# Hybrid layer: gated recurrence, gated linear attention and memory cross-attention

A Trainium2 kernel in Tile, and a series of changes to it. Each change is traced through the code, then its result is given.

The kernel walks the sequence in blocks of 1024 tokens (two units of 512) and, per block, through groups of output channels: `Lru` (gated recurrence with a short convolution), `Xa` (attention over a memory) and `GlaV`/`GlaG`/`GlaQ` (gated linear attention). Each unit issues its projection matmuls as three products of high and low halves into PSUM tag `acc`; most of the rest of its work sits in generators that `tick()` advances between projections, so ScalarE, VectorE and GpSimd work overlaps with the matmuls. Carried state lives in `halo`, `hst` and `s_st`, gated results go to DRAM through `store_y`, and after `p1.close()` a second phase multiplies them by `w_out`, adds `x` and normalises. Semaphores are generated from the recorded reads and writes of each tile. Buffer reuse is governed by the slots of each pool tag: a slot passes on only when every access to its earlier tile is done.

## The inputs

The reference program's inputs, by name, type and shape:

~~~text
x: float32 [1, 4096, 1024]
mem: float32 [1, 256, 1024]
norm_g: float32 [1, 1024]
mem_norm_g: float32 [1, 1024]
w_in: float32 [1, 1024, 4624]
conv_w: float32 [1, 4, 1024]
conv_b: float32 [1, 1024]
lru_w_a: float32 [1, 8, 128, 128]
lru_b_a: float32 [1, 8, 128]
lru_w_i: float32 [1, 8, 128, 128]
lru_b_i: float32 [1, 8, 128]
lru_lambda: float32 [1, 1024]
gla_w_g2: float32 [1, 16, 256]
gla_b_g: float32 [1, 256]
gla_norm_g: float32 [1, 512]
w_mem_kv: float32 [1, 1024, 1024]
w_out: float32 [1, 2048, 1024]
final_norm_g: float32 [1024]
~~~

## The kernel

This version passes the check below.

~~~python
import math
from contextlib import ExitStack
import concourse.bass as bass
import concourse.tile as tile
from concourse import bass_utils, mybir
from concourse.masks import make_identity, make_upper_triangular
from concourse._compat import with_exitstack
F32 = mybir.dt.float32
F32R = mybir.dt.float32r
BF16 = mybir.dt.bfloat16
U32 = mybir.dt.uint32
AF = mybir.ActivationFunctionType
ALU = mybir.AluOpType
AX = mybir.AxisListType
PSUM = bass.MemoryType.PSUM
DRAM = bass.MemoryType.DRAM
P = 128
D = 1024
KT = 8
UNIT = 512
NU = 2
BLK = UNIT * NU
NSUB = BLK // P
EPS = 1e-6
LW = 1152
C_CW, C_CB, C_BA, C_BI, C_LAM, C_BG, C_GN = 0, 32, 40, 48, 56, 64, 66
NPRM = 70
@with_exitstack
def hybrid_layer(ctx: ExitStack, tc: tile.TileContext, x, mem, norm_g, mem_norm_g, final_g,
                 w_lru, w_oth, w_glr, w_g2, w_mem, w_out, prm, out):
    nc = tc.nc
    T = x.shape[0]
    nblk = T // BLK
    ntb = T // P
    dram = ctx.enter_context(tc.tile_pool(name="dram", bufs=1, space=DRAM))
    y_ds = [dram.tile([NSUB, P, 16, P], F32, name=f"y_d{b}", tag=f"y_d{b}") for b in range(nblk)]
    ps = ctx.enter_context(tc.tile_pool(name="ps", bufs=4, space=PSUM))
    cst = ctx.enter_context(tc.tile_pool(name="cst", bufs=1))
    small = ctx.enter_context(tc.tile_pool(name="small", bufs=4))
    def acc(name):
        return ps.tile([P, 512], F32, tag="acc", name=name)
    def aux(name):
        return ps.tile([P, 512], F32, tag="aux", name=name)
    ident = cst.tile([P, P], F32, name="ident")
    make_identity(nc, ident)
    mhalf = cst.tile([P, 4], F32, name="mhalf")
    nc.gpsimd.memset(mhalf, -0.5)
    prm_sb = cst.tile([P, NPRM], F32, name="prm_sb")
    nc.sync.dma_start(out=prm_sb, in_=prm)
    def col(c, n=1):
        return prm_sb[:, c:c + n]
    def rstd_of(ss, n, cols, tag):
        ms = small.tile([P, cols], F32, tag=tag + "m", name=tag + "m")
        nc.gpsimd.tensor_scalar(out=ms, in0=ss, scalar1=1.0 / n, scalar2=EPS, op0=ALU.mult, op1=ALU.add)
        r = small.tile([P, cols], F32, tag=tag + "r", name=tag + "r")
        nc.gpsimd.tensor_tensor(out=r, in0=ms, in1=mhalf[:, :cols], op=ALU.pow)
        return r
    def mm3(o, w_hi, w_lo, r_hi, r_lo, start, stop):
        nc.tensor.matmul(o, w_hi, r_hi, start=start, stop=False)
        nc.tensor.matmul(o, w_hi, r_lo, start=False, stop=False)
        nc.tensor.matmul(o, w_lo, r_hi, start=False, stop=stop)
    hp = ctx.enter_context(tc.tile_pool(name="hp", bufs=2))
    p1 = ExitStack()
    c1 = p1.enter_context(tc.tile_pool(name="c1", bufs=1))
    xp = p1.enter_context(tc.tile_pool(name="xp", bufs=2))
    wp = p1.enter_context(tc.tile_pool(name="wp", bufs=2))
    wk = p1.enter_context(tc.tile_pool(name="wk", bufs=2))
    wk1 = p1.enter_context(tc.tile_pool(name="wk1", bufs=1))
    active = []
    def tick():
        for g in list(active):
            if next(g, None) is None:
                active.remove(g)
    def spawn(g):
        active.append(g)
    def big(tag, dt=F32):
        return wk.tile([P, BLK], dt, tag=tag, name=tag)
    def one(tag, dt=F32, w=512):
        return wk1.tile([P, w], dt, tag=tag, name=tag)
    def prep_load(src, tok, g_b):
        xt = xp.tile([P, D], F32, tag="x", name="xt")
        nc.sync.dma_start(out=xt, in_=src[tok * P:(tok + 1) * P, :])
        junk = wk.tile([P, D], BF16, tag="t2", name="junk")
        ss = small.tile([P, 1], F32, tag="xss", name="xss")
        nc.scalar.activation(out=junk, in_=xt, func=AF.Square, accum_out=ss)
        r = rstd_of(ss, D, 1, "x")
        nc.vector.scalar_tensor_tensor(out=xt, in0=xt, scalar=r, in1=g_b, op0=ALU.mult, op1=ALU.mult)
        return xt
    def prep_tr(xt, hh, hl, c):
        for half in range(2):
            pt = aux("pt").rearrange("p (k t) -> p k t", k=4)
            for k in range(4):
                kt = half * 4 + k
                nc.tensor.transpose(out=pt[:, k, :], in_=xt[:, kt * P:(kt + 1) * P], identity=ident)
            dst = (slice(None), slice(half * 4, half * 4 + 4), slice(c * P, (c + 1) * P))
            nc.scalar.copy(out=hh[dst], in_=pt)
            nc.vector.tensor_tensor(out=hl[dst], in0=pt, in1=hh.bitcast(F32)[dst], op=ALU.subtract)
    def h_tiles():
        hh = hp.tile([P, KT, UNIT], F32R, tag="hh", name="hh")
        hl = hp.tile([P, KT, UNIT], F32R, tag="hl", name="hl")
        return hh, hl
    def load_group(srcs, width):
        hi = wp.tile([P, 2, LW], F32R, tag="whi", name="whi")
        lo = wp.tile([P, 2, LW], F32R, tag="wlo", name="wlo")
        for i, s in enumerate(srcs):
            raw = wp.tile([P, LW], F32, tag="raw", name="raw")
            nc.sync.dma_start(out=raw[:, :width], in_=s)
            nc.scalar.copy(out=hi[:, i, :width], in_=raw[:, :width])
            nc.vector.tensor_tensor(out=lo[:, i, :width], in0=raw[:, :width],
                                    in1=hi.bitcast(F32)[:, i, :width], op=ALU.subtract)
        return hi, lo
    def proj(o, wg, i, h, n=UNIT):
        hi, lo = wg
        hh, hl = h
        for kt in range(KT):
            s = slice(kt * P, (kt + 1) * P)
            mm3(o, hi[:, i, s], lo[:, i, s], hh[:, kt, :n], hl[:, kt, :n], kt == 0, kt == KT - 1)
    ng_b = c1.tile([P, D], F32, name="ng_b")
    nc.sync.dma_start(out=ng_b, in_=norm_g.partition_broadcast(P))
    cmask = c1.tile([P, P], F32, name="cmask")
    make_upper_triangular(nc, cmask)
    ones = c1.tile([P, P], F32, name="ones")
    nc.gpsimd.memset(ones, 1.0)
    attm = []
    for i in range(4):
        t = c1.tile([P, 2, P], F32, name=f"attm{i}")
        nc.gpsimd.memset(t, 0.0)
        attm.append(t)
    qzt = []
    for i in range(2):
        t = c1.tile([P, 4, 2, P], F32, name=f"qz{i}")
        nc.gpsimd.memset(t, 0.0)
        qzt.append(t)
    halo = cst.tile([P, 8, 3], F32, name="halo")
    nc.gpsimd.memset(halo, 0.0)
    hst = cst.tile([P, 8], F32, name="hst")
    nc.gpsimd.memset(hst, 0.0)
    s_st = []
    for p in range(2):
        t = c1.tile([P, P], F32, name=f"s_st{p}")
        nc.gpsimd.memset(t, 0.0)
        s_st.append(t)
    lam = col(C_LAM, 8)
    sc = cst.tile([P, 8, 8], F32, name="sc")
    e_ = sc[:, 0, :]
    nc.scalar.activation(out=e_, in_=lam, func=AF.Abs)
    nc.scalar.activation(out=e_, in_=e_, func=AF.Exp, scale=-1.0)
    d_ = sc[:, 1, :]
    nc.vector.tensor_scalar(out=d_, in0=e_, scalar1=2.0, scalar2=None, op0=ALU.add)
    nc.vector.reciprocal(out=d_, in_=d_)
    s_ = sc[:, 2, :]
    nc.vector.tensor_tensor(out=s_, in0=e_, in1=d_, op=ALU.mult)
    s2_ = sc[:, 3, :]
    nc.vector.tensor_tensor(out=s2_, in0=s_, in1=s_, op=ALU.mult)
    q_ = sc[:, 4, :]
    nc.vector.tensor_scalar(out=q_, in0=s2_, scalar1=1.0 / 19, scalar2=1.0 / 17, op0=ALU.mult, op1=ALU.add)
    for n in (15, 13, 11, 9, 7, 5, 3, 1):
        nc.vector.tensor_tensor(out=q_, in0=q_, in1=s2_, op=ALU.mult)
        nc.vector.tensor_scalar(out=q_, in0=q_, scalar1=1.0 / n, scalar2=None, op0=ALU.add)
    nc.vector.tensor_tensor(out=q_, in0=q_, in1=s_, op=ALU.mult)
    m_ = sc[:, 5, :]
    nc.vector.tensor_scalar(out=m_, in0=lam, scalar1=-1.0, scalar2=0.0, op0=ALU.mult, op1=ALU.max)
    c8 = cst.tile([P, 8], F32, name="c8")
    nc.vector.scalar_tensor_tensor(out=c8, in0=q_, scalar=2.0, in1=m_, op0=ALU.mult, op1=ALU.add)
    nc.vector.tensor_scalar(out=c8, in0=c8, scalar1=8.0, scalar2=None, op0=ALU.mult)
    c8n = cst.tile([P, 8], F32, name="c8n")
    nc.vector.tensor_scalar(out=c8n, in0=c8, scalar1=-1.0, scalar2=None, op0=ALU.mult)
    nbg = c1.tile([P, 2], F32, name="nbg")
    nc.vector.tensor_scalar(out=nbg, in0=col(C_BG, 2), scalar1=-1.0, scalar2=None, op0=ALU.mult)
    glr_raw = wk1.tile([P, KT, 16], F32, tag="uhi", name="glr_raw")
    nc.sync.dma_start(out=glr_raw, in_=w_glr)
    wglr = c1.tile([P, KT, 3, 2, 16], F32R, name="wglr")
    for r in range(3):
        nc.scalar.copy(out=wglr[:, :, r, 0, :], in_=glr_raw)
    for r in range(3):
        nc.vector.tensor_tensor(out=wglr[:, :, r, 1, :], in0=glr_raw,
                                in1=wglr.bitcast(F32)[:, :, r, 0, :], op=ALU.subtract)
    w2raw = wk1.tile([96, 256], F32, tag="ulo", name="w2raw")
    nc.sync.dma_start(out=w2raw, in_=w_g2)
    w2 = c1.tile([96, 256], F32R, name="w2")
    nc.scalar.copy(out=w2, in_=w2raw)
    nc.vector.tensor_tensor(out=w2[32:64, :], in0=w2raw[32:64, :], in1=w2.bitcast(F32)[32:64, :], op=ALU.subtract)
    km_hi = c1.tile([P, 4, 256], F32R, name="km_hi")
    km_lo = c1.tile([P, 4, 256], F32R, name="km_lo")
    vm_hi = c1.tile([P, 2, 512], F32R, name="vm_hi")
    vm_lo = c1.tile([P, 2, 512], F32R, name="vm_lo")
    def usl(u):
        return slice(u * UNIT, (u + 1) * UNIT)
    def prep_gen(src, tok0, hsel, n, g_b, per):
        h = None
        ready = [prep_load(src, tok0 + c, g_b) for c in range(2)]
        yield 1
        for c in range(n):
            if h is None:
                h = h_tiles()
                hsel(h)
            prep_tr(ready[c], h[0], h[1], c)
            if c + 2 < n:
                ready.append(prep_load(src, tok0 + c + 2, g_b))
            if c % per == per - 1:
                yield 1
    def silu_gate(wg, i, h, sg, u):
        g = acc("gate")
        proj(g, wg, i, h)
        def post():
            nc.scalar.activation(out=sg[:, usl(u)], in_=g, func=AF.Sigmoid)
            nc.vector.tensor_tensor(out=sg[:, usl(u)], in0=sg[:, usl(u)], in1=g, op=ALU.mult)
            yield 1
        spawn(post())
    def store_y(b, ct, y):
        nc.sync.dma_start(out=y_ds[b][:, :, ct, :].rearrange("s p t -> p s t"),
                          in_=y.rearrange("p (s t) -> p s t", t=P))
    class Group:
        def __init__(self, b, j, wg):
            self.b, self.j, self.wg = b, j, wg
            self.setup()
        def setup(self):
            pass
    class Lru(Group):
        def setup(self):
            self.sg = self.rr = None
        def unit(self, u, h):
            wg = self.wg
            o = acc("u")
            proj(o, wg, 0, h)
            spawn(self.post(u, o))
            yield 1
            if self.sg is None:
                self.sg = big("sg")
            silu_gate(wg, 1, h, self.sg, u)
            yield 1
        def post(self, u, o):
            b, j, (hi, lo) = self.b, self.j, self.wg
            uc = wk.tile([P, UNIT], F32, tag="uc", name="uc")
            nc.scalar.activation(out=uc, in_=o, func=AF.Identity, scale=col(C_CW + 24 + j), bias=col(C_CB + j))
            for d in range(1, 4):
                w = col(C_CW + (3 - d) * 8 + j)
                nc.vector.scalar_tensor_tensor(out=uc[:, d:UNIT], in0=o[:, 0:UNIT - d], scalar=w,
                                               in1=uc[:, d:UNIT], op0=ALU.mult, op1=ALU.add)
                nc.vector.scalar_tensor_tensor(out=uc[:, 0:d], in0=halo[:, j, 3 - d:3], scalar=w,
                                               in1=uc[:, 0:d], op0=ALU.mult, op1=ALU.add)
            nc.vector.tensor_copy(out=halo[:, j, :], in_=o[:, UNIT - 3:UNIT])
            uhi, ulo = one("uhi", F32R), one("ulo", F32R)
            nc.scalar.copy(out=uhi, in_=uc)
            nc.vector.tensor_tensor(out=ulo, in0=uc, in1=uhi.bitcast(F32), op=ALU.subtract)
            yield 1
            yield 1
            if self.rr is None:
                self.rr, self.ii = big("r"), big("i")
            rr, ii, sg = self.rr, self.ii, self.sg
            pr, pi = aux("pr"), aux("pi")
            mm3(pr, hi[:, 0, 1024:1152], lo[:, 0, 1024:1152], uhi, ulo, True, True)
            mm3(pi, hi[:, 1, 1024:1152], lo[:, 1, 1024:1152], uhi, ulo, True, True)
            nc.scalar.activation(out=rr[:, usl(u)], in_=pr, func=AF.Sigmoid, bias=col(C_BA + j))
            nc.scalar.activation(out=ii[:, usl(u)], in_=pi, func=AF.Sigmoid, bias=col(C_BI + j))
            nc.vector.tensor_tensor(out=ii[:, usl(u)], in0=ii[:, usl(u)], in1=uc, op=ALU.mult)
            if u < NU - 1:
                return
            yield 1
            aa = big("a")
            nc.scalar.activation(out=aa, in_=rr, func=AF.Exp, scale=c8n[:, j:j + 1])
            nc.scalar.activation(out=rr, in_=rr, func=AF.Tanh, scale=c8[:, j:j + 1])
            for v in range(NU):
                a2 = wk.tile([P, UNIT], F32, tag="t2", name="a2")
                nc.scalar.activation(out=a2, in_=aa[:, usl(v)], func=AF.Square)
                nc.vector.scalar_tensor_tensor(out=rr[:, usl(v)], in0=a2, scalar=1.0, in1=rr[:, usl(v)],
                                               op0=ALU.add, op1=ALU.mult)
            nc.scalar.activation(out=rr, in_=rr, func=AF.Sqrt)
            nc.vector.tensor_tensor(out=ii, in0=ii, in1=rr, op=ALU.mult)
            nc.vector.tensor_tensor_scan(out=ii, data0=aa, data1=ii, initial=hst[:, j:j + 1],
                                         op0=ALU.mult, op1=ALU.add)
            nc.vector.tensor_copy(out=hst[:, j:j + 1], in_=ii[:, BLK - 1:BLK])
            nc.vector.tensor_tensor(out=ii, in0=ii, in1=sg, op=ALU.mult)
            store_y(b, j, ii)
            yield 1
    class Xa(Group):
        def setup(self):
            self.sg = None
        def unit(self, u, h):
            wg = self.wg
            o = acc("q")
            proj(o, wg, 0, h)
            spawn(self.post(u, o))
            yield 1
            if self.sg is None:
                self.sg = big("sg")
            silu_gate(wg, 1, h, self.sg, u)
            yield 1
        def post(self, u, o):
            j = self.j
            SC = P ** -0.5
            qhi, qlo = one("uhi", F32R), one("ulo", F32R)
            nc.scalar.copy(out=qhi, in_=o)
            nc.vector.tensor_tensor(out=qlo, in0=o, in1=qhi.bitcast(F32), op=ALU.subtract)
            yield 1
            pts = []
            for c2 in range(2):
                sp = aux("sp").rearrange("p (c m) -> p c m", c=2)
                for c in range(2):
                    t = slice((2 * c2 + c) * P, (2 * c2 + c + 1) * P)
                    nc.tensor.matmul(sp[:, c, :], qhi[:, t], km_hi[:, j, :], start=True, stop=False)
                    nc.tensor.matmul(sp[:, c, :], qhi[:, t], km_lo[:, j, :], start=False, stop=False)
                    nc.tensor.matmul(sp[:, c, :], qlo[:, t], km_hi[:, j, :], start=False, stop=True)
                nm = small.tile([P, 2], F32, tag="nm", name="nm")
                nc.vector.tensor_reduce(out=nm, in_=sp, op=ALU.max, axis=AX.X)
                nc.vector.tensor_scalar(out=nm, in0=nm, scalar1=-SC, scalar2=None, op0=ALU.mult)
                pe = wk.tile([P, 2, 256], F32, tag="t2", name="pe")
                sm = small.tile([P, 2], F32, tag="sm", name="sm")
                for c in range(2):
                    nc.scalar.activation(out=pe[:, c, :], in_=sp[:, c, :], func=AF.Exp, scale=SC,
                                         bias=nm[:, c:c + 1], accum_out=sm[:, c:c + 1])
                nc.vector.reciprocal(out=sm, in_=sm)
                for c in range(2):
                    nc.vector.tensor_scalar(out=pe[:, c, :], in0=pe[:, c, :], scalar1=sm[:, c:c + 1],
                                            scalar2=None, op0=ALU.mult)
                pts.append(pe)
            yield 1
            phi = wk.tile([P, 2, UNIT], F32R, tag="r", name="phi")
            plo = wk.tile([P, 2, UNIT], F32R, tag="a", name="plo")
            for m in range(2):
                pt = aux("pT")
                for c in range(4):
                    nc.tensor.transpose(out=pt[:, c * P:(c + 1) * P],
                                        in_=pts[c // 2][:, c % 2, m * P:(m + 1) * P], identity=ident)
                nc.scalar.copy(out=phi[:, m, :], in_=pt)
                nc.vector.tensor_tensor(out=plo[:, m, :], in0=pt, in1=phi.bitcast(F32)[:, m, :], op=ALU.subtract)
            yield 1
            ov = aux("ov")
            d = slice(j * P, (j + 1) * P)
            for m in range(2):
                mm3(ov, vm_hi[:, m, d], vm_lo[:, m, d], phi[:, m, :], plo[:, m, :], m == 0, m == 1)
            sg = self.sg
            nc.vector.tensor_tensor(out=sg[:, usl(u)], in0=ov, in1=sg[:, usl(u)], op=ALU.mult)
            if u == NU - 1:
                store_y(self.b, 12 + j, sg)
            yield 1
    gla = [{}, {}]
    def glr_unit(st, u, h):
        if u == 0:
            st["gr"] = wk1.tile([P, BLK], F32R, tag="glr", name="glr")
        gr = st["gr"]
        o = acc("glr")
        for kt in range(KT):
            w = wglr[:, kt].rearrange("p a b c -> p (a b c)")
            nc.tensor.matmul(o[0:96, :], w, h[0][:, kt, :], start=kt == 0, stop=False)
            nc.tensor.matmul(o[0:96, :], w, h[1][:, kt, :], start=False, stop=kt == KT - 1)
        nc.scalar.copy(out=gr[0:96, usl(u)], in_=o[0:96, :])
        nc.vector.tensor_tensor(out=gr[64:96, usl(u)], in0=o[64:96, :],
                                in1=gr.bitcast(F32)[64:96, usl(u)], op=ALU.subtract)
    class GlaV(Group):
        def setup(self):
            gla[self.j].clear()
            gla[self.j]["v"] = [None, None]
        def unit(self, u, h):
            hi, lo = self.wg
            vt = wk.tile([P, 4, 256], F32, tag="ra"[u], name="v")
            gla[self.j]["v"][u] = vt
            for c2 in range(2):
                o = acc("vp").rearrange("p (c d) -> p c d", c=2)
                for c in range(2):
                    t = slice((2 * c2 + c) * P, (2 * c2 + c + 1) * P)
                    for kt in range(KT):
                        s = slice((kt % 4) * 256, (kt % 4 + 1) * 256)
                        wh, wl = hi[:, kt // 4, s], lo[:, kt // 4, s]
                        hh, hl = h[0][:, kt, t], h[1][:, kt, t]
                        nc.tensor.matmul(o[:, c, :], hh, wh, start=kt == 0, stop=False)
                        nc.tensor.matmul(o[:, c, :], hh, wl, start=False, stop=False)
                        nc.tensor.matmul(o[:, c, :], hl, wh, start=False, stop=kt == KT - 1)
                nc.scalar.copy(out=vt[:, 2 * c2:2 * c2 + 2, :], in_=o)
                yield 1
    class GlaG(Group):
        def setup(self):
            gla[self.j]["sg"] = [None, None]
        def unit(self, u, h):
            sgs = gla[self.j]["sg"]
            for hd in range(2):
                if sgs[hd] is None:
                    sgs[hd] = big("sg")
                silu_gate(self.wg, hd, h, sgs[hd], u)
                yield 1
    def gla_decay(p):
        gr = gla_lr["gr"]
        az, rl = big("r"), big("a")
        for u in range(NU):
            z = aux("z")
            nc.tensor.matmul(z, w2[:, p * P:(p + 1) * P], gr[0:96, usl(u)], start=True, stop=True)
            nc.scalar.activation(out=az[:, usl(u)], in_=z, func=AF.Abs, bias=col(C_BG + p))
            nc.scalar.activation(out=rl[:, usl(u)], in_=z, func=AF.Relu, scale=-1.0, bias=nbg[:, p:p + 1])
        nc.scalar.activation(out=az, in_=az, func=AF.Exp, scale=-1.0)
        nc.scalar.activation(out=az, in_=az, func=AF.Ln, bias=1.0)
        nc.vector.tensor_tensor(out=rl, in0=rl, in1=az, op=ALU.add)
        for s in range(NSUB):
            t = slice(s * P, (s + 1) * P)
            nc.vector.tensor_tensor_scan(out=az[:, t], data0=ones, data1=rl[:, t], initial=0.0,
                                         op0=ALU.mult, op1=ALU.add)
        v3 = lambda t: t.rearrange("p (s t) -> p s t", t=P)
        mid = v3(az)[:, :, 63:64]
        em = small.tile([P, NSUB], F32, tag="em", name="em", bufs=2)
        nc.scalar.activation(out=em.unsqueeze(2), in_=mid, func=AF.Exp, scale=-1.0 / 16)
        nc.vector.tensor_tensor(out=v3(rl), in0=v3(az), in1=mid.broadcast_to([P, NSUB, P]), op=ALU.subtract)
        nc.scalar.activation(out=az, in_=rl, func=AF.Exp, scale=-1.0 / 16)
        nc.scalar.activation(out=rl, in_=rl, func=AF.Exp, scale=1.0 / 16)
        fs = small.tile([P, NSUB], F32, tag="fs", name="fs", bufs=2)
        e2 = v3(az)[:, :, 127:128]
        nc.vector.tensor_tensor(out=fs[:, 0:NSUB - 1].unsqueeze(2), in0=e2[:, 0:NSUB - 1, :],
                                in1=em[:, 1:NSUB].unsqueeze(2), op=ALU.mult)
        nc.vector.tensor_copy(out=fs[:, NSUB - 1:NSUB], in_=e2[:, NSUB - 1, :])
        st = s_st[p]
        nc.vector.tensor_scalar(out=st, in0=st, scalar1=em[:, 0:1], scalar2=None, op0=ALU.mult)
        return az, rl, fs
    class GlaQ(Group):
        def unit(self, u, h):
            g = gla[self.j]
            if "dec" not in g:
                g["dec"] = gla_decay(self.j)
            ep, em_, fs = g["dec"]
            qz = qzt[u]
            o = acc("q")
            proj(o, self.wg, 0, h)
            o3 = o.rearrange("p (s t) -> p s t", t=P)
            ep3 = ep[:, usl(u)].rearrange("p (s t) -> p s t", t=P)
            for hd in range(2):
                r = slice(hd * 64, hd * 64 + 64)
                nc.vector.scalar_tensor_tensor(out=qz[r, :, hd, :], in0=o3[r], scalar=0.125, in1=ep3[r],
                                               op0=ALU.mult, op1=ALU.mult)
            yield 1
            o = acc("k")
            proj(o, self.wg, 1, h)
            spawn(self.post(u, o))
            yield 1
        def post(self, u, o):
            p = self.j
            g = gla[p]
            ep, em_, fs = g["dec"]
            vt, sgs, qz = g["v"][u], g["sg"], qzt[u]
            kd = wk.tile([P, UNIT], F32, tag="uc", name="kd")
            nc.vector.tensor_tensor(out=kd, in0=o, in1=em_[:, usl(u)], op=ALU.mult)
            yield 1
            yield 1
            def att(c2):
                pa = aux("pa").rearrange("p (c a t) -> p c a t", c=2, a=2)
                for c in range(2):
                    s = 2 * c2 + c
                    nc.tensor.matmul(pa[:, c], kd[:, s * P:(s + 1) * P], qz[:, s], start=True, stop=True)
                for c in range(2):
                    nc.vector.copy_predicated(attm[2 * c2 + c],
                                              cmask.bitcast(U32).unsqueeze(1).broadcast_to([P, 2, P]), pa[:, c])
            pk = aux("pk")
            for s in range(4):
                nc.tensor.transpose(out=pk[:, s * P:(s + 1) * P], in_=kd[:, s * P:(s + 1) * P], identity=ident)
            kt_ = wk.tile([P, UNIT], F32, tag="t2", name="ktk")
            nc.scalar.copy(out=kt_, in_=pk)
            att(0)
            yield 1
            att(1)
            pkv = aux("pkv").rearrange("p (s d) -> p s d", d=P)
            for s in range(4):
                for hd in range(2):
                    r = slice(hd * 64, hd * 64 + 64)
                    nc.tensor.matmul(pkv[r, s, :], kt_[:, s * P + hd * 64:s * P + hd * 64 + 64],
                                     vt[:, s, hd * P:(hd + 1) * P], start=True, stop=True)
            sts = [s_st[p]] + [small.tile([P, P], F32, tag="st", name="st", bufs=3) for _ in range(3)]
            def advance(s, dst):
                sub = u * 4 + s
                nc.vector.tensor_tensor(out=dst, in0=sts[s], in1=pkv[:, s, :], op=ALU.add)
                nc.vector.tensor_scalar(out=dst, in0=dst, scalar1=fs[:, sub:sub + 1], scalar2=None, op0=ALU.mult)
            for s in range(3):
                advance(s, sts[s + 1])
            yield 1
            on = big("i").rearrange("p (a d) -> p a d", d=P)
            for c2 in range(2):
                po = aux("po").rearrange("p (a d) -> p a d", d=P)
                for c in range(2):
                    s = 2 * c2 + c
                    for hd in range(2):
                        nc.tensor.matmul(po[:, 2 * c + hd, :], qz[:, s, hd, :], sts[s], start=True, stop=False)
                        nc.tensor.matmul(po[:, 2 * c + hd, :], attm[s][:, hd, :], vt[:, s, hd * P:(hd + 1) * P],
                                         start=False, stop=True)
                if c2 == 0:
                    advance(3, s_st[p])
                sq = wk.tile([P, 4, P], F32, tag="t2", name="sq")
                nc.scalar.activation(out=sq, in_=po, func=AF.Square)
                ss = small.tile([P, 4], F32, tag="oss", name="oss")
                nc.vector.tensor_reduce(out=ss, in_=sq, op=ALU.add, axis=AX.X)
                r = rstd_of(ss, P, 4, "o")
                nc.vector.tensor_tensor(out=on[:, 4 * c2:4 * c2 + 4, :], in0=po, in1=r.unsqueeze(2).broadcast_to([P, 4, P]), op=ALU.mult)
            yield 1
            for hd in range(2):
                pt = aux("pt")
                for s in range(4):
                    nc.tensor.transpose(out=pt[:, s * P:(s + 1) * P], in_=on[:, 2 * s + hd, :],
                                        identity=ident)
                sg = sgs[hd]
                nc.vector.tensor_tensor(out=sg[:, usl(u)], in0=pt, in1=sg[:, usl(u)], op=ALU.mult)
                if u == NU - 1:
                    store_y(self.b, 8 + 2 * p + hd, sg)
            yield 1
    kinds = {"L": Lru, "X": Xa, "V": GlaV, "G": GlaG, "Q": GlaQ}
    def srcs(k, n):
        if k == "L":
            return [w_lru[n, 0], w_lru[n, 1]], LW
        i = 6 + n if k == "X" else 3 * n + "VGQ".index(k)
        return [w_oth[i, 0], w_oth[i, 1]], 1024
    def parse(t):
        return [[(g[0], int(g[1])) for g in e.split("+")] for e in t.split()]
    orders = [parse("V0+G0 Q0 L0 L1 X0 L2 L3 X1 L4 V1 G1 Q1 L5 X2 L6 X3+L7")] * (nblk - 1)
    orders.append(parse("V0+G0 Q0 L0 L1 X0 L2 L3 X1 L4 V1 G1 Q1 X2 L5 X3 L6+L7"))
    flat = [(b, k, n) for b in range(nblk) for e in orders[b] for k, n in e]
    loaded = {}
    gla_lr = {}
    def load_next(i):
        if i < len(flat) and i not in loaded:
            loaded[i] = load_group(*srcs(*flat[i][1:]))
    mg_b = big("sg")
    nc.sync.dma_start(out=mg_b, in_=mem_norm_g.partition_broadcast(P))
    hsel = {}
    mgen = prep_gen(mem, 0, lambda h: hsel.__setitem__("m", h), 2, mg_b, 2)
    for _ in mgen:
        pass
    hm = hsel["m"]
    nc.sync.dma_start(out=ng_b, in_=norm_g.partition_broadcast(P))
    pending_prep = prep_gen(x, 0, lambda h: hsel.__setitem__((0, 0), h), 4, ng_b, 1)
    spawn(pending_prep)
    def mem_post(ct, o):
        if ct < 4:
            nc.scalar.copy(out=km_hi[:, ct, :], in_=o[:, :256])
            nc.vector.tensor_tensor(out=km_lo[:, ct, :], in0=o[:, :256],
                                    in1=km_hi.bitcast(F32)[:, ct, :], op=ALU.subtract)
            return
        j = ct - 4
        vt = one("uhi")
        nc.scalar.copy(out=vt[:, :256], in_=o[:, :256])
        yield 1
        pv = aux("pv").rearrange("p (m d) -> p m d", d=P)
        for m in range(2):
            nc.tensor.transpose(out=pv[:, m, :], in_=vt[:, m * P:(m + 1) * P], identity=ident)
        dst = (slice(None), slice(0, 2), slice(j * P, (j + 1) * P))
        nc.scalar.copy(out=vm_hi[dst], in_=pv[:, 0:2, :])
        nc.vector.tensor_tensor(out=vm_lo[dst], in0=pv[:, 0:2, :], in1=vm_hi.bitcast(F32)[dst],
                                op=ALU.subtract)
        yield 1
    wm = [load_group([w_mem[0], w_mem[1]], 1024)]
    for g in range(4):
        if g < 3:
            wm.append(load_group([w_mem[2 * g + 2], w_mem[2 * g + 3]], 1024))
        else:
            load_next(0)
        for i in range(2):
            o = acc("mkv")
            proj(o[:, :256], wm[g], i, hm, n=256)
            spawn(mem_post(2 * g + i, o))
            tick()
    load_next(1)
    wo = {}
    def wo_split(ct, raw, hi, lo):
        if 8 <= ct < 12:
            gn = col(C_GN + ct - 8)
            nc.scalar.activation(out=hi, in_=raw, func=AF.Copy, scale=gn)
            nc.vector.scalar_tensor_tensor(out=lo, in0=raw, scalar=gn, in1=hi.bitcast(F32),
                                           op0=ALU.mult, op1=ALU.subtract)
        else:
            nc.scalar.copy(out=hi, in_=raw)
            nc.vector.tensor_tensor(out=lo, in0=raw, in1=hi.bitcast(F32), op=ALU.subtract)
        wo[ct] = (hi, lo)
    def wo_gen(cts):
        hi = hp.tile([P, 4, D], F32R, tag="hh", name="wohi")
        lo = hp.tile([P, 4, D], F32R, tag="hl", name="wolo")
        for i, ct in enumerate(cts):
            raw = wp.tile([P, LW], F32, tag="raw", name="raw")
            nc.sync.dma_start(out=raw[:, :D], in_=w_out[ct * P:(ct + 1) * P, :])
            wo_split(ct, raw[:, :D], hi[:, i, :], lo[:, i, :])
            yield 1
    def prep_x(b, u):
        return prep_gen(x, (b * NU + u) * 4, lambda h: hsel.__setitem__((b, u), h), 4, ng_b, 1)
    pos = 0
    for b in range(nblk):
        for ei, e in enumerate(orders[b]):
            last = ei == len(orders[b]) - 1
            if ei == 0:
                while (b, 0) not in hsel or pending_prep in active:
                    tick()
                g1 = prep_x(b, 1)
                next(g1)
                spawn(g1)
            load_next(pos)
            load_next(pos + 1)
            gs = [kinds[k](b, n, loaded.pop(pos + i)) for i, (k, n) in enumerate(e)]
            if last and b + 1 < nblk:
                pending_prep = prep_x(b + 1, 0)
                next(pending_prep)
            for u in range(NU):
                for gi, g in enumerate(gs):
                    if len(gs) > 1 and u == 1 and gi == 1:
                        load_next(pos + 2)
                    if ei == 0 and gi == 0:
                        glr_unit(gla_lr, u, hsel[b, u])
                        tick()
                        if u == 1:
                            gla[0]["dec"] = gla_decay(0)
                    for _ in g.unit(u, hsel[b, u]):
                        tick()
                if last and u == 0:
                    spawn(pending_prep if b + 1 < nblk else wo_gen(range(0, 4)))
            pos += len(gs)
    while active:
        tick()
    p1.close()
    yp = ctx.enter_context(tc.tile_pool(name="yp", bufs=2))
    rp = ctx.enter_context(tc.tile_pool(name="rp", bufs=2))
    w2a = ctx.enter_context(tc.tile_pool(name="w2a", bufs=1))
    w2b = ctx.enter_context(tc.tile_pool(name="w2b", bufs=1))
    fg_b = w2a.tile([P, D], F32, name="fg_b")
    def load_y(tb):
        yr = yp.tile([P, 16, P], F32, tag="yr", name="yr", bufs=1)
        nc.sync.dma_start(out=yr, in_=y_ds[tb // NSUB][tb % NSUB])
        yh = yp.tile([P, 16, P], F32R, tag="yh", name="yh")
        yl = yp.tile([P, 16, P], F32R, tag="yl", name="yl")
        nc.scalar.copy(out=yh, in_=yr)
        nc.vector.tensor_tensor(out=yl, in0=yr, in1=yh.bitcast(F32), op=ALU.subtract)
        xt = rp.tile([P, D], F32, tag="xr", name="xr")
        nc.sync.dma_start(out=xt, in_=x[tb * P:(tb + 1) * P, :])
        return yh, yl, xt, [acc("out"), acc("out")]
    def out_mm(y, ct, n):
        yh, yl, _, o = y
        c = slice(n * 512, (n + 1) * 512)
        hi, lo = wo[ct]
        mm3(o[n], yh[:, ct, :], yl[:, ct, :], hi[:, c], lo[:, c], ct == 0, ct == 15)
    def finish(tb, y):
        _, _, xt, o = y
        for n in range(2):
            c = slice(n * 512, (n + 1) * 512)
            nc.vector.tensor_tensor(out=xt[:, c], in0=xt[:, c], in1=o[n], op=ALU.add)
        junk = rp.tile([P, D], BF16, tag="j2", name="j2")
        ss = small.tile([P, 1], F32, tag="xss", name="fss")
        nc.scalar.activation(out=junk, in_=xt, func=AF.Square, accum_out=ss)
        r = rstd_of(ss, D, 1, "x")
        nc.vector.scalar_tensor_tensor(out=xt, in0=xt, scalar=r, in1=fg_b, op0=ALU.mult, op1=ALU.mult)
        nc.sync.dma_start(out=out[tb * P:(tb + 1) * P, :], in_=xt)
    ys = [load_y(0), load_y(1)]
    for ct in range(16):
        if ct >= 4:
            raw = rp.tile([P, D], F32, tag="wraw", name="wraw", bufs=3)
            nc.sync.dma_start(out=raw, in_=w_out[ct * P:(ct + 1) * P, :])
            if ct == 4:
                hi4 = hp.tile([P, 4, D], F32R, tag="hh", name="wohi")
                lo4 = hp.tile([P, 4, D], F32R, tag="hl", name="wolo")
            if ct < 8:
                hi, lo = hi4[:, ct - 4, :], lo4[:, ct - 4, :]
            else:
                wpool = w2a if ct < 10 else w2b
                hi = wpool.tile([P, D], F32R, name=f"wohi{ct}")
                lo = wpool.tile([P, D], F32R, name=f"wolo{ct}")
            wo_split(ct, raw, hi, lo)
        for y in ys:
            for n in range(2):
                out_mm(y, ct, n)
    nc.sync.dma_start(out=fg_b, in_=final_g.partition_broadcast(P))
    for tb in range(2):
        finish(tb, ys[tb])
    for tb in range(2, ntb):
        y = load_y(tb)
        for n in range(2):
            for ct in range(16):
                out_mm(y, ct, n)
        finish(tb, y)
def _pack(inputs):
    import numpy as np
    a = {k: np.asarray(v) for k, v in inputs.items()}
    w = a["w_in"][0]
    o_u, o_q, o_k, o_v, o_lr, o_xa, o_g = 0, 1024, 1280, 1536, 2048, 2064, 2576
    def ct(mat, c, n=128):
        return mat[:, c:c + n].reshape(8, 128, n).transpose(1, 0, 2).reshape(128, 8 * n)
    wa, wi = a["lru_w_a"][0], a["lru_w_i"][0]
    w_lru = np.stack([np.stack([
        np.concatenate([ct(w, o_u + 128 * j), wa[j]], 1),
        np.concatenate([ct(w, o_g + 128 * j), wi[j]], 1)]) for j in range(8)])
    oth = []
    for p in range(2):
        v = ct(w, o_v + 256 * p, 256)
        oth.append([v[:, :1024], v[:, 1024:]])
        oth.append([ct(w, o_g + 1024 + 256 * p), ct(w, o_g + 1024 + 256 * p + 128)])
        oth.append([ct(w, o_q + 128 * p), ct(w, o_k + 128 * p)])
    for j in range(4):
        oth.append([ct(w, o_xa + 128 * j), ct(w, o_g + 1536 + 128 * j)])
    w_oth = np.stack([np.stack(o) for o in oth])
    w_mem = np.stack([ct(a["w_mem_kv"][0], 128 * c) for c in range(8)])
    w_glr = w[:, o_lr:o_lr + 16].reshape(8, 128, 16).transpose(1, 0, 2)
    w_g2 = np.tile(a["gla_w_g2"][0], (6, 1))
    def chan(v):
        return v.reshape(-1, 128).T
    prm = np.concatenate(
        [chan(a["conv_w"][0][t]) for t in range(4)]
        + [chan(a["conv_b"][0]), chan(a["lru_b_a"][0].reshape(-1)), chan(a["lru_b_i"][0].reshape(-1)),
           chan(a["lru_lambda"][0]), chan(a["gla_b_g"][0]), chan(a["gla_norm_g"][0])], axis=1)
    return {
        "x": a["x"][0], "mem": a["mem"][0], "norm_g": a["norm_g"][0], "mem_norm_g": a["mem_norm_g"][0],
        "final_g": a["final_norm_g"], "w_lru": w_lru, "w_oth": w_oth, "w_glr": w_glr, "w_g2": w_g2,
        "w_mem": w_mem, "w_out": a["w_out"][0], "prm": prm,
    }
def kernel(**inputs):
    import numpy as np
    import concourse.bacc as bacc
    from concourse.bass_utils import run_bass_kernel_spmd
    nc = bacc.Bacc("TRN2", target_bir_lowering=False, num_devices=1)
    arrays, args = {}, []
    for name, v in _pack(inputs).items():
        v = np.ascontiguousarray(v)
        arrays[f"in_{name}"] = v
        args.append(nc.dram_tensor(f"in_{name}", v.shape, mybir.dt.from_np(v.dtype), kind="ExternalInput").ap())
    seq = arrays["in_x"].shape[0]
    args.append(nc.dram_tensor("out_0", (seq, D), F32, kind="ExternalOutput").ap())
    with tile.TileContext(nc) as tc:
        hybrid_layer(tc, *args)
    r = run_bass_kernel_spmd(nc, [arrays], core_ids=[0])
    return r.results[0]["out_0"].reshape(1, seq, D)
~~~

## The check

Each version is built for the chip and then run in the instruction-level simulator with its race detector on. The run must end, and the outputs must be finite and agree with the reference within bounds. A version can fail by a data race (a PSUM bank conflict among them), a semaphore race, a deadlock, NaN or inf, wrong values, a read of memory that it has not written, or a refusal by the build. The simulator fills memory that was never written with NaN and refuses most reads of bytes that still belong to an earlier tile. Tile gives a tile its slot at its first write; tiles of one tag take their slots in the order in which the code first writes them, while other ready work may be reordered; a deadlock over slots is found when the kernel is built.

## Change 1, to the kernel above

~~~diff
--- before.py
+++ after.py
@@ -167,7 +167,7 @@
     nc.vector.tensor_scalar(out=c8n, in0=c8, scalar1=-1.0, scalar2=None, op0=ALU.mult)
     nbg = c1.tile([P, 2], F32, name="nbg")
     nc.vector.tensor_scalar(out=nbg, in0=col(C_BG, 2), scalar1=-1.0, scalar2=None, op0=ALU.mult)
-    glr_raw = wk1.tile([P, KT, 16], F32, tag="uhi", name="glr_raw")
+    glr_raw = wk1.tile([P, KT, 16], F32, tag="uc", name="glr_raw")
     nc.sync.dma_start(out=glr_raw, in_=w_glr)
     wglr = c1.tile([P, KT, 3, 2, 16], F32R, name="wglr")
     for r in range(3):
@@ -175,7 +175,7 @@
     for r in range(3):
         nc.vector.tensor_tensor(out=wglr[:, :, r, 1, :], in0=glr_raw,
                                 in1=wglr.bitcast(F32)[:, :, r, 0, :], op=ALU.subtract)
-    w2raw = wk1.tile([96, 256], F32, tag="ulo", name="w2raw")
+    w2raw = wk1.tile([96, 256], F32, tag="up", name="w2raw")
     nc.sync.dma_start(out=w2raw, in_=w_g2)
     w2 = c1.tile([96, 256], F32R, name="w2")
     nc.scalar.copy(out=w2, in_=w2raw)
~~~

The two setup staging tiles, `glr_raw` and `w2raw`, move within pool `wk1` from tags `uhi` and `ulo` to tags `uc` and `up`, which no other tile of that pool uses. Two things are to be checked: whether all pools open alongside `wk1` fit in a partition of SBUF with its set of slots, and whether tag `uc` in `wk1` is separate from tag `uc` in `wk`.

`wk1` has one slot per tag. `uhi` and `ulo` take 2 KiB each, because `Lru.post` and `Xa.post` still write [P, 512] tiles there, and `glr` takes 4 KiB. `uc` adds KT * 16 * 4 = 512 bytes and `up` adds 256 * 4 = 1 KiB, so the pool asks for 9.5 KiB per partition.

The pools opened earlier stay open beside it. With every tile row padded to 32 bytes they take: `cst` 1.25 KiB, `small` 2.6, `hp` 64, `c1` 38.0, `xp` 8, `wp` 45 and `wk` 40, which is 198.9 KiB. The Trainium skill, page "SBUF — State Buffer", gives 208 KiB usable on trn2 after the descriptor scratch. About 9.1 KiB remain, and 9.5 KiB do not fit.

Slots belong to a pool. The two 2 KiB slots of `uc` in `wk` are already inside its 40 KiB, and `wk1` cannot borrow them, so its `uc` is a separate slot with its own bytes. No other tag shrinks in exchange, and the build cannot place `wk1`.

Verdict: the build refuses it.

Result: the version was refused by the build.

~~~text
ValueError: Not enough space for pool "wk1" with 9.5 kb per partition, max_allocated=0 in MemoryType.SB. There was 8.9375 kb per partition left
  Pool allocated at kernel.py:68
  line 713, in kernel: hybrid_layer(tc, *args)
~~~

## Change 2, to the kernel above

~~~diff
--- before.py
+++ after.py
@@ -411,7 +411,7 @@
     class GlaQ(Group):
         def unit(self, u, h):
             g = gla[self.j]
-            if "dec" not in g:
+            if u == 0:
                 g["dec"] = gla_decay(self.j)
             ep, em_, fs = g["dec"]
             qz = qzt[u]
@@ -501,11 +501,9 @@
             return [w_lru[n, 0], w_lru[n, 1]], LW
         i = 6 + n if k == "X" else 3 * n + "VGQ".index(k)
         return [w_oth[i, 0], w_oth[i, 1]], 1024
-    def parse(t):
-        return [[(g[0], int(g[1])) for g in e.split("+")] for e in t.split()]
-    orders = [parse("V0+G0 Q0 L0 L1 X0 L2 L3 X1 L4 V1 G1 Q1 L5 X2 L6 X3+L7")] * (nblk - 1)
-    orders.append(parse("V0+G0 Q0 L0 L1 X0 L2 L3 X1 L4 V1 G1 Q1 X2 L5 X3 L6+L7"))
-    flat = [(b, k, n) for b in range(nblk) for e in orders[b] for k, n in e]
+    order = "X0+X1 L0 L1 V0 G0 Q0 L2 L3 X2 L4 V1 G1 Q1 X3 L5 L6+L7".split()
+    order = [[(g[0], int(g[1])) for g in e.split("+")] for e in order]
+    flat = [(b, k, n) for b in range(nblk) for e in order for k, n in e]
     loaded = {}
     gla_lr = {}
     def load_next(i):
@@ -574,8 +572,8 @@
         return prep_gen(x, (b * NU + u) * 4, lambda h: hsel.__setitem__((b, u), h), 4, ng_b, 1)
     pos = 0
     for b in range(nblk):
-        for ei, e in enumerate(orders[b]):
-            last = ei == len(orders[b]) - 1
+        for ei, e in enumerate(order):
+            last = ei == len(order) - 1
             if ei == 0:
                 while (b, 0) not in hsel or pending_prep in active:
                     tick()
@@ -592,11 +590,9 @@
                 for gi, g in enumerate(gs):
                     if len(gs) > 1 and u == 1 and gi == 1:
                         load_next(pos + 2)
-                    if ei == 0 and gi == 0:
+                    if ei == 1:
                         glr_unit(gla_lr, u, hsel[b, u])
                         tick()
-                        if u == 1:
-                            gla[0]["dec"] = gla_decay(0)
                     for _ in g.unit(u, hsel[b, u]):
                         tick()
                 if last and u == 0:
@@ -607,9 +603,9 @@
     p1.close()
     yp = ctx.enter_context(tc.tile_pool(name="yp", bufs=2))
     rp = ctx.enter_context(tc.tile_pool(name="rp", bufs=2))
-    w2a = ctx.enter_context(tc.tile_pool(name="w2a", bufs=1))
-    w2b = ctx.enter_context(tc.tile_pool(name="w2b", bufs=1))
-    fg_b = w2a.tile([P, D], F32, name="fg_b")
+    w2p = ctx.enter_context(tc.tile_pool(name="w2p", bufs=1))
+    fg_b = w2p.tile([P, D], F32, name="fg_b")
+    nc.sync.dma_start(out=fg_b, in_=final_g.partition_broadcast(P))
     def load_y(tb):
         yr = yp.tile([P, 16, P], F32, tag="yr", name="yr", bufs=1)
         nc.sync.dma_start(out=yr, in_=y_ds[tb // NSUB][tb % NSUB])
@@ -647,14 +643,12 @@
             if ct < 8:
                 hi, lo = hi4[:, ct - 4, :], lo4[:, ct - 4, :]
             else:
-                wpool = w2a if ct < 10 else w2b
-                hi = wpool.tile([P, D], F32R, name=f"wohi{ct}")
-                lo = wpool.tile([P, D], F32R, name=f"wolo{ct}")
+                hi = w2p.tile([P, D], F32R, name=f"wohi{ct}")
+                lo = w2p.tile([P, D], F32R, name=f"wolo{ct}")
             wo_split(ct, raw, hi, lo)
         for y in ys:
             for n in range(2):
                 out_mm(y, ct, n)
-    nc.sync.dma_start(out=fg_b, in_=final_g.partition_broadcast(P))
     for tb in range(2):
         finish(tb, ys[tb])
     for tb in range(2, ntb):
~~~

The groups run in one new order for every block, with `glr_unit` called at `ei == 1` and `gla_decay` only from `GlaQ.unit` at `u == 0`; `w2a` and `w2b` merge into `w2p`, and `fg_b` loads earlier. Two things are to be checked: whether `glr_unit` has written both halves of `gr` before each `gla_decay` reads them, and whether tags `r`, `a`, `sg` and `t2` free slots in the new order.

Element 1 is `L0`, a single group, so `if ei == 1` calls `glr_unit` once per `u`: `u` = 0 takes a new `gr` and writes columns 0–511, `u` = 1 writes 512–1023. `gla_decay` runs at `u == 0` of `Q0` (element 5) and `Q1` (element 12), so both halves are written before either call reads them. The one `glr` slot is next written in the following block, after `Q1`. Each `s_st[p]` is scaled once per block. The four ticks of `X0+X1` at `u` = 0 run all four `prep_tr` steps of `prep_x(b, 1)`, so `hsel[b, 1]` is complete before `u` = 1 reads it.

At `Q0`, `r` holds the first `v` and `az`, `a` holds the second `v` and `rl`; `L1` finished with its `rr` and `aa` during `V0`. The `rr` of `L2` takes the slot of `az`, last read for `qz`. Its `sg` waits until the second `Q0` post has stored the `G0` gates, and the `Q0` posts use nothing of `L2`'s gate.

In `t2`, the second `pe` of `X3` waits for the later `kt_`, which the `pkv` matmuls release. The `sp` behind that `pe` holds one of four `aux` slots, so `pkv` still gets one and no circle closes.

Verdict: it passes the check.

Result: the version passed the check.

## Change 3, on top of change 2

~~~diff
--- before.py
+++ after.py
@@ -231,19 +231,18 @@
             yield 1
         def post(self, u, o):
             b, j, (hi, lo) = self.b, self.j, self.wg
-            uc = wk.tile([P, UNIT], F32, tag="uc", name="uc")
+            up = one("up", w=515)
+            nc.vector.tensor_copy(out=up[:, 0:3], in_=halo[:, j, :])
+            nc.scalar.copy(out=up[:, 3:515], in_=o)
+            nc.vector.tensor_copy(out=halo[:, j, :], in_=up[:, 512:515])
+            uc = one("uc")
             nc.scalar.activation(out=uc, in_=o, func=AF.Identity, scale=col(C_CW + 24 + j), bias=col(C_CB + j))
-            for d in range(1, 4):
-                w = col(C_CW + (3 - d) * 8 + j)
-                nc.vector.scalar_tensor_tensor(out=uc[:, d:UNIT], in0=o[:, 0:UNIT - d], scalar=w,
-                                               in1=uc[:, d:UNIT], op0=ALU.mult, op1=ALU.add)
-                nc.vector.scalar_tensor_tensor(out=uc[:, 0:d], in0=halo[:, j, 3 - d:3], scalar=w,
-                                               in1=uc[:, 0:d], op0=ALU.mult, op1=ALU.add)
-            nc.vector.tensor_copy(out=halo[:, j, :], in_=o[:, UNIT - 3:UNIT])
+            for t in range(3):
+                nc.vector.scalar_tensor_tensor(out=uc, in0=up[:, t:t + 512], scalar=col(C_CW + t * 8 + j),
+                                               in1=uc, op0=ALU.mult, op1=ALU.add)
             uhi, ulo = one("uhi", F32R), one("ulo", F32R)
             nc.scalar.copy(out=uhi, in_=uc)
             nc.vector.tensor_tensor(out=ulo, in0=uc, in1=uhi.bitcast(F32), op=ALU.subtract)
-            yield 1
             yield 1
             if self.rr is None:
                 self.rr, self.ii = big("r"), big("i")
@@ -433,11 +432,15 @@
             g = gla[p]
             ep, em_, fs = g["dec"]
             vt, sgs, qz = g["v"][u], g["sg"], qzt[u]
-            kd = wk.tile([P, UNIT], F32, tag="uc", name="kd")
+            kd = one("uc")
             nc.vector.tensor_tensor(out=kd, in0=o, in1=em_[:, usl(u)], op=ALU.mult)
             yield 1
-            yield 1
-            def att(c2):
+            pk = aux("pk")
+            for s in range(4):
+                nc.tensor.transpose(out=pk[:, s * P:(s + 1) * P], in_=kd[:, s * P:(s + 1) * P], identity=ident)
+            kt_ = one("up", w=512)
+            nc.scalar.copy(out=kt_, in_=pk)
+            for c2 in range(2):
                 pa = aux("pa").rearrange("p (c a t) -> p c a t", c=2, a=2)
                 for c in range(2):
                     s = 2 * c2 + c
@@ -445,14 +448,7 @@
                 for c in range(2):
                     nc.vector.copy_predicated(attm[2 * c2 + c],
                                               cmask.bitcast(U32).unsqueeze(1).broadcast_to([P, 2, P]), pa[:, c])
-            pk = aux("pk")
-            for s in range(4):
-                nc.tensor.transpose(out=pk[:, s * P:(s + 1) * P], in_=kd[:, s * P:(s + 1) * P], identity=ident)
-            kt_ = wk.tile([P, UNIT], F32, tag="t2", name="ktk")
-            nc.scalar.copy(out=kt_, in_=pk)
-            att(0)
-            yield 1
-            att(1)
+            yield 1
             pkv = aux("pkv").rearrange("p (s d) -> p s d", d=P)
             for s in range(4):
                 for hd in range(2):
@@ -467,7 +463,7 @@
             for s in range(3):
                 advance(s, sts[s + 1])
             yield 1
-            on = big("i").rearrange("p (a d) -> p a d", d=P)
+            on = []
             for c2 in range(2):
                 po = aux("po").rearrange("p (a d) -> p a d", d=P)
                 for c in range(2):
@@ -483,12 +479,14 @@
                 ss = small.tile([P, 4], F32, tag="oss", name="oss")
                 nc.vector.tensor_reduce(out=ss, in_=sq, op=ALU.add, axis=AX.X)
                 r = rstd_of(ss, P, 4, "o")
-                nc.vector.tensor_tensor(out=on[:, 4 * c2:4 * c2 + 4, :], in0=po, in1=r.unsqueeze(2).broadcast_to([P, 4, P]), op=ALU.mult)
+                ot = wk1.tile([P, 4, P], F32, tag="uhi" if c2 == 0 else "ulo", name="on")
+                nc.vector.tensor_tensor(out=ot, in0=po, in1=r.unsqueeze(2).broadcast_to([P, 4, P]), op=ALU.mult)
+                on.append(ot)
             yield 1
             for hd in range(2):
                 pt = aux("pt")
                 for s in range(4):
-                    nc.tensor.transpose(out=pt[:, s * P:(s + 1) * P], in_=on[:, 2 * s + hd, :],
+                    nc.tensor.transpose(out=pt[:, s * P:(s + 1) * P], in_=on[s // 2][:, 2 * (s % 2) + hd, :],
                                         identity=ident)
                 sg = sgs[hd]
                 nc.vector.tensor_tensor(out=sg[:, usl(u)], in0=pt, in1=sg[:, usl(u)], op=ALU.mult)
@@ -526,7 +524,7 @@
                                     in1=km_hi.bitcast(F32)[:, ct, :], op=ALU.subtract)
             return
         j = ct - 4
-        vt = one("uhi")
+        vt = one("uc")
         nc.scalar.copy(out=vt[:, :256], in_=o[:, :256])
         yield 1
         pv = aux("pv").rearrange("p (m d) -> p m d", d=P)
@@ -607,7 +605,7 @@
     fg_b = w2p.tile([P, D], F32, name="fg_b")
     nc.sync.dma_start(out=fg_b, in_=final_g.partition_broadcast(P))
     def load_y(tb):
-        yr = yp.tile([P, 16, P], F32, tag="yr", name="yr", bufs=1)
+        yr = yp.tile([P, 16, P], F32, tag="yr", name="yr")
         nc.sync.dma_start(out=yr, in_=y_ds[tb // NSUB][tb % NSUB])
         yh = yp.tile([P, 16, P], F32R, tag="yh", name="yh")
         yl = yp.tile([P, 16, P], F32R, tag="yl", name="yl")
@@ -635,7 +633,7 @@
     ys = [load_y(0), load_y(1)]
     for ct in range(16):
         if ct >= 4:
-            raw = rp.tile([P, D], F32, tag="wraw", name="wraw", bufs=3)
+            raw = rp.tile([P, D], F32, tag="wraw", name="wraw")
             nc.sync.dma_start(out=raw, in_=w_out[ct * P:(ct + 1) * P, :])
             if ct == 4:
                 hi4 = hp.tile([P, 4, D], F32R, tag="hh", name="wohi")
~~~

The Lru convolution goes through a padded tile `up`, several GLA and memory temporaries move to single-slot `wk1` tags, one `yield` leaves `Lru.post` and one leaves `GlaQ.post`, and `yr` and `wraw` get two slots each. Two things are to be checked: whether every tile of `uc`, `up`, `uhi` and `ulo` gets its slot without waiting on work that needs that tile, and whether the output-phase pools fit in SBUF.

`Lru.post` finishes with `up` before its yield, and one tick later reads `uc`, `uhi` and `ulo` for the last time, before another Lru post starts. The crowded place follows `Q0`. `L2`'s `up` waits for the second post's `kt_`, which the `pkv` matmuls release; its `uhi` waits for the first post's `ot`, which the `pt` transposes release. Neither needs an `L2` tile.

The second post's `ot` waits for `L2`'s `uhi` and `ulo`. The `pr` and `pi` matmuls free them, and these take `aux` slots before that post's `po`. After `Q1`, the `sp` matmuls of `X3` free `qhi` and `qlo`; the second post's `sq` waits for `pe`, which the `pT` transposes release while two `po` tiles hold only two of four `aux` slots. No circle closes.

In the output phase `cst`, `small` and `hp` take 67.9 KiB, `yp` 48, `rp` 20 and `w2p` 68: 203.9 KiB of the 208 KiB that the Trainium skill, page "SBUF — State Buffer", gives. Before it, `wk` drops to 36 and `wk1` grows to 12.03, for 206.9.

Verdict: it passes the check.

Result: the version passed the check.

## Change 4, on top of change 3

~~~diff
--- before.py
+++ after.py
@@ -167,7 +167,7 @@
     nc.vector.tensor_scalar(out=c8n, in0=c8, scalar1=-1.0, scalar2=None, op0=ALU.mult)
     nbg = c1.tile([P, 2], F32, name="nbg")
     nc.vector.tensor_scalar(out=nbg, in0=col(C_BG, 2), scalar1=-1.0, scalar2=None, op0=ALU.mult)
-    glr_raw = wk1.tile([P, KT, 16], F32, tag="uhi", name="glr_raw")
+    glr_raw = wk1.tile([P, KT, 16], F32, tag="uc", name="glr_raw")
     nc.sync.dma_start(out=glr_raw, in_=w_glr)
     wglr = c1.tile([P, KT, 3, 2, 16], F32R, name="wglr")
     for r in range(3):
@@ -175,7 +175,7 @@
     for r in range(3):
         nc.vector.tensor_tensor(out=wglr[:, :, r, 1, :], in0=glr_raw,
                                 in1=wglr.bitcast(F32)[:, :, r, 0, :], op=ALU.subtract)
-    w2raw = wk1.tile([96, 256], F32, tag="ulo", name="w2raw")
+    w2raw = wk1.tile([96, 256], F32, tag="up", name="w2raw")
     nc.sync.dma_start(out=w2raw, in_=w_g2)
     w2 = c1.tile([96, 256], F32R, name="w2")
     nc.scalar.copy(out=w2, in_=w2raw)
~~~

The setup tiles `glr_raw` and `w2raw` now take the `wk1` tags `uc` and `up`, shared with later work, in place of `uhi` and `ulo`. Two things are to be checked: whether the reads of `glr_raw` that build `wglr` finish before `vt` in `mem_post` takes the `uc` slot, and whether the reads of `w2raw` that build `w2` finish before the first later tile of `up` is written.

`glr_raw` is read six times: three `nc.scalar.copy` into `wglr[:, :, r, 0, :]` and three subtractions into `wglr[:, :, r, 1, :]`. They need only the DMA of `w_glr` and the bytes of `wglr` in `c1`. The next `uc` tile in code order is `vt` for `ct` = 4, since `mem_post` returns earlier for `ct < 4`. `wk1` has one slot per tag, so the copy into `vt[:, :256]` is held until all six reads are done, and none of the six uses anything `mem_post` makes. The slot passes on in order.

`w2raw` is read twice: the copy into `w2` and the subtraction over rows 32–63. Both need only the DMA of `w_g2` and `w2` in `c1`. The next `up` tile is `one("up", w=515)` in the first `Lru.post`, that of `L0` in element 1, whose first write is held until both reads are done.

The staging tiles take 512 and 1024 bytes, inside slots of 2048 and 2080 bytes (2060 before padding) set by later tiles, so the pool grows by nothing.

Verdict: it passes the check.

Result: the version passed the check.

## Change 5, on top of change 2

~~~diff
--- before.py
+++ after.py
@@ -411,7 +411,7 @@
     class GlaQ(Group):
         def unit(self, u, h):
             g = gla[self.j]
-            if u == 0:
+            if "dec" not in g:
                 g["dec"] = gla_decay(self.j)
             ep, em_, fs = g["dec"]
             qz = qzt[u]
@@ -635,7 +635,7 @@
     ys = [load_y(0), load_y(1)]
     for ct in range(16):
         if ct >= 4:
-            raw = rp.tile([P, D], F32, tag="wraw", name="wraw", bufs=3)
+            raw = rp.tile([P, D], F32, tag="wraw", name="wraw")
             nc.sync.dma_start(out=raw, in_=w_out[ct * P:(ct + 1) * P, :])
             if ct == 4:
                 hi4 = hp.tile([P, 4, D], F32R, tag="hh", name="wohi")
~~~

`GlaQ.unit` computes `gla_decay` when `"dec"` is missing from `g` instead of at `u == 0`, and tag `wraw` goes from three slots to two. Two things are to be checked: whether `"dec"` is absent at the first `GlaQ` unit of every block and present at the second, and whether each `wraw` slot is released by `wo_split` before the load two `ct` later needs it.

`GlaV.setup` runs `gla[self.j].clear()` whenever a `V` group is built, which happens for `V0` and for `V1` once per block, ahead of `Q0` and `Q1` in the order. In the version it starts from, the only line that stores `"dec"` is the one in `GlaQ.unit`. At `u` = 0 the key is therefore absent and `gla_decay` runs; at `u` = 1 it is present and the same `ep, em_, fs` are reused. Each `s_st[p]` is scaled once per block, and both posts read the matching `fs`.

`wraw` carries 12 loads, `ct` 4 to 15, over two slots. `wo_split` reads a `raw` twice, on ScalarE for `hi` and on VectorE for `lo`, and the load two `ct` later is held until both reads are done.

The destinations are slices of `hi4` and `lo4` in `hp` for `ct` below 8, and tiles of `w2p` with one name each above. The `hp` slots come free from projections of the first phase. No split needs a later load, so every slot is released in turn.

Verdict: it passes the check.

Result: the version passed the check.

## Change 6, to the kernel above

~~~diff
--- before.py
+++ after.py
@@ -411,7 +411,7 @@
     class GlaQ(Group):
         def unit(self, u, h):
             g = gla[self.j]
-            if "dec" not in g:
+            if u == 0:
                 g["dec"] = gla_decay(self.j)
             ep, em_, fs = g["dec"]
             qz = qzt[u]
~~~

`GlaQ.unit` now calls `gla_decay` whenever `u == 0`, instead of only when `"dec"` is missing from `g`. Two things are to be checked: whether tags `r` and `a` have slots for every `az` and `rl` while the `v` tiles are live, and whether `s_st[p]` is scaled by `em[:, 0:1]` exactly once per block for each `p`.

In the element `V0+G0`, `v` for `u` = 0 takes a slot of `r`. At `u` = 1 the line `gla[0]["dec"] = gla_decay(0)` takes one slot each of `r` and `a` for `az` and `rl`, and `v` for `u` = 1 takes the other slot of `a`. `Q0` at `u` = 0 now calls `gla_decay(0)` again. It replaces `g["dec"]`, so nothing reads the first pair after its own call; both slots are free for the second pair. The slots suffice.

`gla_decay` ends by multiplying `s_st[p]` in place by `em[:, 0:1]`. For `p` = 1 that happens once per block. For `p` = 0 it happens twice: at `ei == 0`, `u == 1`, and again in `Q0`. The factor is exp(-mid/16), where `mid` sums 64 positive terms, so it is below one.

In the first block `s_st[0]` is still zero and the extra factor is harmless. From the second block on, the carried state enters `po` and `advance` as `sts[0]`, shrunk by the extra factor, so the rows after each block boundary of 1024 tokens lose history. The outputs are finite, ordered and wrong.

Verdict: it gives wrong values.

Result: the version gave wrong values.

~~~text
output 0 (1, 4096, 1024): relative error 3.077e-02 (under 2e-2 is asked for); farthest at (0, 1027, 374): 2.4986557960510254 for -3.98569655418396
~~~
